# A change to a kernel

A Trainium2 kernel in raw Bass. Each change is traced through the code before it is run; then its result is given, and at the end why.

## The inputs

From the reference program:

~~~python
D_MODEL = 1024
BATCH = 1
SEQ = 512
DEPTH = 2
N_MIXERS = 3
EXPAND = 2
D_INNER = EXPAND * D_MODEL
GLA_HEADS = 4
GLA_DK = D_MODEL // GLA_HEADS
GLA_DV = D_INNER // GLA_HEADS
GLA_RANK = 16
GLA_GATE_NORM = 16.0
GLA_CHUNK = 64
DSA_HEADS = 16
DSA_HEAD_DIM = D_INNER // DSA_HEADS
IDX_HEADS = 8
IDX_DIM = 64
TOPK_MAX = 256
Q_BLOCK = 128
ATTN_SCALE = DSA_HEAD_DIM ** -0.5
INDEX_SCALE = (IDX_HEADS ** -0.5) * (IDX_DIM ** -0.5)
CONV_WIDTH = 31
ROPE_THETA = 500000.0
DSA_ROT_DIM = DSA_HEAD_DIM // 4
IDX_ROT_DIM = IDX_DIM // 4
PLE_DIM = 256
ALPHA = (2 * DEPTH) ** 0.25
BETA = (8 * DEPTH) ** -0.25
NORM_EPS = 1e-5
GLA_IN = 2 * GLA_HEADS * GLA_DK + 2 * D_INNER + GLA_RANK
DSA_IN = 2 * D_INNER + 2 * DSA_HEAD_DIM + IDX_HEADS * IDX_DIM + IDX_DIM + IDX_HEADS
CONV_IN = 3 * D_INNER
DEPTH_2 = 1
N_GROUPS = 5
HEAD_DIM = 64
GROUP_HEADS = 4
GROUP_W = GROUP_HEADS * HEAD_DIM
MIX_W = N_GROUPS * GROUP_W
N_MEM = 256
CHUNK = 128
CONV_K = 4
RWKV_DECAY_RANK = 16
EPS = 1e-6
def setup_inputs(seed=0):
    out = dict(first_inputs(seed))
    for name, value in second_inputs(seed + 1).items():
        if name != "x":
            out[name + "_2"] = value
    return out
def setup_inputs(seed=0):
    import zlib
    import numpy as np
    out = dict(_drawn_inputs(seed))
    spreads = {}
    factors = {'gla_b_a': 5.111,
     'gla_gn_g': 8.0,
     'sgu_norm_g_2': 24.543,
     'sgu_b_2': 11.357,
     'fox_q_g_2': 8.0,
     'fox_k_g_2': 8.0,
     'mlstm_conv_b_2': 24.234,
     'mlstm_i_b_2': 64.0,
     'mlstm_f_b_2': 39.76,
     'rwkv_w2_2': 7.352,
     'rwkv_a0_2': 6.832,
     'rwkv_k_k_2': 200.0,
     'rwkv_k_a_2': 3.127,
     'rwkv_ln_g_2': 9.198,
     'mem_norm_g_2': 8.0,
     'mem_q_g_2': 8.0,
     'mem_k_g_2': 8.0,
     'mlstm_out_g_2': 6.084}
    for name, (base, spread) in spreads.items():
        noise = np.random.default_rng([zlib.crc32(name.encode()), seed]).standard_normal(out[name].shape)
        drawn = base * np.exp(spread * noise) if base else spread * noise
        out[name] = jnp.asarray(drawn.astype(out[name].dtype))
    for name, factor in factors.items():
        out[name] = (out[name] * factor).astype(out[name].dtype)
    return out
~~~

## The kernel

This version passes the check below. Parts that the changes do not touch are left out, as marked.

~~~python
from contextlib import ExitStack
import numpy as np
import concourse.bass as bass
from concourse import mybir
from concourse.alu_op_type import AluOpType as ALU
F32 = mybir.dt.float32
F32R = mybir.dt.float32r
I32 = mybir.dt.int32
U32 = mybir.dt.uint32
ACT = mybir.ActivationFunctionType
AX = mybir.AxisListType.X
P = 128
# ... lines 13 to 15 left out
KD = D // P
DI = 2048
KI = DI // P
# ... lines 19 to 32 left out
        self.past = {}
# ... lines 34 to 59 left out
class Program:
# ... lines 61 to 63 left out
        self.sem = Semaphores(nc, self.ctx)
# ... lines 65 to 76 left out
        self.w_high_made, self.w_low_made = (self.ctx.enter_context(self.nc.semaphore(n)) for n in ("w_high_made", "w_low_made"))
# ... lines 78 to 97 left out
    def add_rows(self, w, tiles, a, b):
        sources, at = [], 0
        for first, last in tiles:
# ... lines 101 to 143 left out
    def split_low(self, pool, upto=None, parts=1, halved=None):
        while self.lows < self.highs and (upto is None or self.splits[self.lows] < upto):
            i, n = self.lows, self.splits[self.lows]
            _, k, cols, _, _ = self.chunks[n]
            pool.wait_ge(self.w_high_made, i + 1)
            low, whole, high = (self.slot(w, m % RING, k, cols) for w, m in ((self.w_low, i), (self.w_ring, n), (self.w_high, i)))
            steps = 2 if n == halved else parts
            for a in range(steps):
                if a and n == halved:
                    ins.then_inc(self.sem["half_low"], self.sem.add("half_low", 1))
                part = slice(a * k // steps, (a + 1) * k // steps)
                ins = self.nc.gpsimd.tensor_tensor(low[:, part], whole[:, part], high[:, part].bitcast(F32), ALU.subtract)
            ins.then_inc(self.w_low_made, 1)
            self.lows += 1
    def chunk(self, pe, n, half_low=None):
        _, k, cols, split, landed = self.chunks[n]
        if half_low is not None:
            pe.wait_ge(*half_low)
            return [self.slot(w, split % RING, k, cols) for w in (self.w_high, self.w_low)]
        if split is None:
            pe.wait_ge(self.w_landed[n % RING], landed)
            return self.slot(self.w_ring, n % RING, k, cols)
        pe.wait_ge(self.w_low_made, split + 1)
        return [self.slot(w, split % RING, k, cols) for w in (self.w_high, self.w_low)]
# ... lines 168 to 176 left out
    sem, past, add = g.sem, g.sem.past, g.sem.add
# ... lines 178 to 187 left out
    sem, past, add = g.sem, g.sem.past, g.sem.add
# ... lines 189 to 193 left out
    sem, past, add = g.sem, g.sem.past, g.sem.add
# ... lines 195 to 204 left out
def split_feature_major_pe(g, pe, before, src, nk, nt, banks, ks=None):
    sem, past, add = g.sem, g.sem.past, g.sem.add
# ... lines 207 to 213 left out
def split_feature_major_act(g, act, before, dst, nk, banks, scale=None, ks=None):
    sem, past, add = g.sem, g.sem.past, g.sem.add
# ... lines 216 to 219 left out
def split_feature_major_dve(g, dve, before, dst, nk, banks, scale=None, ks=None):
    sem, past, add = g.sem, g.sem.past, g.sem.add
# ... lines 222 to 226 left out
def phase_load(g):
    nc, t, ps = g.nc, g.t, g.ps
    NFQ = HALF + IDX_HALF
    sem, past, count, add = g.sem, g.sem.past, g.sem.count, g.sem.add
# ... lines 231 to 234 left out
    with ExitStack() as stack:
# ... lines 236 to 243 left out
        both = g.sb(stack, "both", [P, 2, NT, NFQ])
# ... lines 245 to 248 left out
        if block:
# ... lines 250 to 353 left out
            def _(pool):
# ... lines 355 to 369 left out
                g.split_low(pool)
# ... lines 371 to 396 left out
    g.sem.end_phase(barrier=False)
def phase_gla(g, mix_a, mix_b, gT, first):
    nc, t = g.nc, g.t
    sem, past, count, add = g.sem, g.sem.past, g.sem.count, g.sem.add
# ... lines 401 to 404 left out
    with ExitStack() as stack:
# ... lines 406 to 429 left out
        ps = g.ps
# ... lines 431 to 448 left out
        if block:
            @block.tensor
            def _(pe):
# ... lines 452 to 465 left out
                for c in range(4):
                    for half in range(HALVES):
                        opening = c == 0 and half == 0
                        if opening:
                            pe.wait_ge(*g.first_low)
                            w = [g.slot(part, 0, KD, CHUNK) for part in (g.w_high, g.w_low)]
                        else:
                            w = g.chunk(pe, c_v + HALVES * c + half)
                        done = "v_ready" if half == HALVES - 1 else "v_half"
                        for j in range(NT):
# ... lines 476 to 478 left out
                            if opening:
# ... lines 480 to 482 left out
                            for k in range(KD):
                                if opening and j == 0 and k == KD // 2:
# ... lines 485 to 489 left out
                        if opening:
# ... lines 491 to 528 left out
                for n in range(2 * NF):
                    if n % 2 == 0:
                        w = g.chunk(pe, c_q + n // 2)
# ... lines 532 to 545 left out
                for c in range(4):
                    for half in range(HALVES):
                        w = g.chunk(pe, c_z + HALVES * c + half)
                        done = "z_ready" if half == HALVES - 1 else "z_half"
                        for j in range(NT):
# ... lines 551 to 557 left out
                            if c and half == 1:
# ... lines 559 to 561 left out
                                split_feature_major_pe(g, pe, 0, v_tok, KI, NT, [0, 1, 2, 3], [4 * (c - 1) + j])
# ... lines 563 to 565 left out
                def last_turns(pe):
                    pe.wait_ge(*gated)
                    for k in range(KI - 4, KI):
                        for j in range(NT):
                            ins = nc.tensor.transpose(ps[:, 4 + k % 4, j * P:(j + 1) * P], v_tok[:, j, k * P:(k + 1) * P], g.ident[:])
                        ins.then_inc(turned_whole, 1)
                g.last_turns = last_turns
                g.gT_made = sem["turned_low"], past["turned_low"]
            @block.scalar
            def _(act):
# ... lines 576 to 647 left out
                for n in range(16):
# ... lines 649 to 654 left out
                    if n >= 4:
                        split_feature_major_act(g, act, 0, gT, KI, [0, 1, 2, 3], scale=g.col("gla_gn_g"), ks=[n - 4])
                    if n % 4 == 3:
                        g.split_high(act, c_z + n // 2 + 3)
                split_feature_major_act(g, act, 0, gT, KI, [4, 5, 6, 7], scale=g.col("gla_gn_g"), ks=range(KI - 4, KI))
            @block.vector
            def _(dve):
# ... lines 662 to 738 left out
                for n in range(16):
# ... lines 740 to 745 left out
                    if n >= 4:
                        split_feature_major_dve(g, dve, 0, gT, KI, [0, 1, 2, 3], scale=g.col("gla_gn_g"), ks=[n - 4])
                split_feature_major_dve(g, dve, 0, gT, KI, [4, 5, 6, 7], scale=g.col("gla_gn_g"), ks=range(KI - 4, KI))
            @block.gpsimd
            def _(pool):
                g.split_low(pool)
# ... lines 752 to 755 left out
    g.sem.end_phase(barrier=False)
def turn_token_tile_pe(g, pe, seen, src, j, banks):
    sem, past, add = g.sem, g.sem.past, g.sem.add
    for half, bank in enumerate(banks):
# ... lines 760 to 764 left out
    sem, past, add = g.sem, g.sem.past, g.sem.add
    for half, bank in enumerate(banks):
# ... lines 767 to 770 left out
    sem, past, add = g.sem, g.sem.past, g.sem.add
    for half, bank in enumerate(banks):
        dve.wait_ge(sem["turned_high"], past["turned_high"] + seen + half + 1)
        at = slice(half * KD // 2, (half + 1) * KD // 2), slice(j * P, (j + 1) * P)
        g.nc.vector.tensor_tensor(dst[1][:, at[0], at[1]], g.ps[:, bank, :].rearrange("p (k t) -> p k t", t=P), dst[0][:, at[0], at[1]].bitcast(F32),
                                  ALU.subtract).then_inc(sem["turned_low"], add("turned_low", 1))
def phase_post(g, layer, gT, first, then_norm, gT_at):
    nc, t = g.nc, g.t
    sem, past, count, add = g.sem, g.sem.past, g.sem.count, g.sem.add
    NH = D // COLS
    KP = 2
    HALVES = COLS // CHUNK
    LAST = NH * HALVES - 1
    ps = g.ps
    end = first + 2 * D // CHUNK + D // CHUNK
    gates = first + 2 * NH * HALVES
    x_from = t["x"][0].rearrange("(j p) d -> p j d", p=P) if layer == 0 else g.x_dram
    normed_banks = lambda j: (2 * (j % 2), 2 * (j % 2) + 1)
    final_banks = lambda j: (j, NT + j)
    with ExitStack() as stack:
        x = r = g.sb(stack, f"x{layer}", [P, NT, D])
        scaled = g.alias(f"x_scaled{layer}", [P, NT, D], F32, gT_at)
        early_ple = [(0, 0), (0, 1), (0, 2), (0, 3), (1, 0), (1, 1)]
        ple_bank = lambda u: NT + 1 + u // 2
        ple = g.alias(f"ple{layer}", [P, len(early_ple), COLS], F32, gT_at + 4 * NT * D)
        w_ple = g.sb(stack, f"w_ple{layer}", [P, KP, D])
        gain = g.sb(stack, f"gain{layer}", [P, D])
        shift = g.sb(stack, f"shift{layer}", [P, D])
        p_tok = g.sb(stack, f"p_tok{layer}", [P, NT, KP * P])
        next_gain = p_tok[:].rearrange("p j a -> p (j a)")
        pT = g.sb(stack, f"pT{layer}", [P, KP, T])
        gate = g.sb(stack, f"gate{layer}", [P, 2, COLS])
        stats = g.sb(stack, f"stats{layer}", [P, NT, NH, 6])
        moments = g.sb(stack, f"moments{layer}", [P, NT, 2])
        rstd = g.sb(stack, f"rstd_x{layer}", [P, NT])
        sumsq = g.sb(stack, f"sumsq_x{layer}", [P, NH, NT])
        block = g.block
        gT_made, gT_count = g.gT_made
        gT_done = gT_made, gT_count + KI
        last_turns = g.last_turns
        if block:
            @block.tensor
            def _(pe):
                def part(w, n, c, j):
                    cols = slice((n % HALVES) * CHUNK, (n % HALVES + 1) * CHUNK)
                    for k in range(KD):
# ... lines 817 to 834 stand in the diff
                        to_feature_major_pe(g, pe, (0, 0), p_tok, KP, NT, [6, 7])
                def normed(j):
                    if j == 0:
                        pe.wait_ge(sem["y_added"], past["y_added"] + NT)
                    elif j >= 2:
                        pe.wait_ge(sem["turned_low"], past["turned_low"] + 2 * (j - 1))
                    pe.wait_ge(sem["normed"], past["normed"] + j + 1)
                    turn_token_tile_pe(g, pe, 2 * j, r, j, normed_banks(j))
                wa = g.chunk(pe, first + 2 * LAST)
                for j in range(NT - 1):
                    part(wa, LAST, 0, j)
                wb = g.chunk(pe, first + 2 * LAST + 1)
                part(wb, LAST, 1, 0).then_inc(sem["y_last"], add("y_last", 1))
                part(wb, LAST, 1, 1).then_inc(sem["y_last"], add("y_last", 1))
                part(wa, LAST, 0, NT - 1).then_inc(sem["y_last_half"], add("y_last_half", 1))
                g.release("y_last_half")
                part(wb, LAST, 1, 2).then_inc(sem["y_last"], add("y_last", 1))
                normed(0)
                part(wb, LAST, 1, 3).then_inc(sem["y_last"], add("y_last", 1))
                g.release("y_last")
                normed(1)
                pe.wait_ge(sem["w_ple_landed"], past["w_ple_landed"] + 16)
                def embed(bank, n, j):
                    for k in range(KP):
                        ins = g.product(ps[:, bank, :], pT[:, k, j * P:(j + 1) * P], w_ple[:, k, n * COLS:(n + 1) * COLS], k == 0, k == KP - 1)
                    return ins
                def embed_early(u):
                    if u % 2 == 0:
                        pe.wait_ge(sem["y_added"], past["y_added"] + NT + ple_bank(u) - NT + 1)
                    else:
                        pe.wait_ge(sem["ple_copied"], past["ple_copied"] + u)
                    embed(ple_bank(u), *early_ple[u]).then_inc(sem["ple_early"], add("ple_early", 1))
                embed_early(0)
                turned_whole, turned_low = sem["turned_whole"], (sem["turned_low"], past["turned_low"] + 2 * NT)
                x_made = (sem["x_scaled"], past["x_scaled"]) if then_norm else (sem["x_added"], past["x_added"] + (NH - 1) * NT)
                add("turned_whole", 2 * NT)
                def final(pe, j):
                    pe.wait_ge(x_made[0], x_made[1] + j + 1)
                    for half, bank in enumerate(final_banks(j)):
                        for k in range(KD // 2):
                            at = (half * KD // 2 + k) * P
                            ins = nc.tensor.transpose(ps[:, bank, k * P:(k + 1) * P], (scaled if then_norm else x)[:, j, at:at + P], g.ident[:])
                        ins.then_inc(turned_whole, 1)
# ... lines 878 to 880 left out
                for n in range(NH):
                    for half in range(HALVES):
                        first_chunk = n == 0 and half == 0
                        w = g.chunk(pe, gates + HALVES * n + half, (sem["half_low"], past["half_low"] + 1) if first_chunk else None)
                        done = "gate_ready" if half == HALVES - 1 else "gate_half"
                        for j in range(NT):
# ... lines 887 to 895 left out
                            for k in range(KD):
                                if first_chunk and j == 0 and k == KD // 2:
                                    w = g.chunk(pe, gates)
# ... lines 899 to 1082 left out
            def _(pool):
                g.split_low(pool, gates + 1, halved=gates)
                pool.wait_ge(sem["normed"], past["normed"] + NT)
                g.split_low(pool)
# ... lines 1087 to 1098 left out
    g.sem.end_phase(barrier=False)
# ... lines 1100 to 1111 left out
def phase_dsa(g, qT, zT, gT, first):
    nc, t, ps = g.nc, g.t, g.ps
    sem, past, count, add = g.sem, g.sem.past, g.sem.count, g.sem.add
    IT = IDX_HEADS * IDX_DIM // P
    with ExitStack() as stack:
# ... lines 1117 to 1158 left out
        if block:
            @block.tensor
            def _(pe):
                w = g.chunk(pe, c_kv)
# ... lines 1163 to 1174 left out
                for i in range(IT):
                    if i % PER == 0:
                        w = g.chunk(pe, c_qi + i // PER)
# ... lines 1178 to 1182 left out
                w = g.chunk(pe, c_ki)
# ... lines 1184 to 1187 left out
                chunk = [None]
                def project(n, ks=range(KD)):
                    if n == 0 and 0 in ks:
                        chunk[0] = g.chunk(pe, c_heads, (sem["half_low"], past["half_low"] + 1))
                    elif n == 0:
                        chunk[0] = g.chunk(pe, c_heads)
                    elif n % PER == 0 and 0 in ks:
                        chunk[0] = g.chunk(pe, c_heads + n // PER)
                    w = chunk[0]
# ... lines 1197 to 1477 left out
            def _(pool):
# ... lines 1479 to 1494 left out
                def project(n):
                    if n % PER == PER - 1:
                        g.split_low(pool, c_heads + n // PER + 1 + RING)
                def turn_query(h):
                    turn(qT[0:R, h, :], R, "q_rotated")
                g.split_low(pool, c_heads + RING, halved=c_heads)
# ... lines 1501 to 1510 left out
                g.split_low(pool)
# ... lines 1512 to 1514 left out
    g.gT_made = sem["head_low"], past["head_low"]
    g.last_turns = lambda pe: None
    g.sem.end_phase(barrier=False)
# ... lines 1518 to 1535 left out
SECOND_CHUNKS = {"uA": [(A0, A0 + GW)], "vA": [(A0 + GW, A0 + 2 * GW)],
# ... lines 1537 to 1539 left out
                 "zA": [(A0 + 2 * GW, B0)], "zB": [(B0 + 3 * GW + GH, C0)],
# ... lines 1541 to 1544 left out
def phase_project(g, s, first):
    nc, t, ps = g.nc, g.t, g.ps
    sem, past, count, add = g.sem, g.sem.past, g.sem.count, g.sem.add
    w2 = {name: i for i, name in enumerate(SECOND_CHUNKS)}
    c_in = first
    end = first + len(w2)
    tiles = []
    def tok(c, col, width, engine, what):
        tiles.extend((w2[c], col, width, j, engine, what) for j in range(NT))
    def fm(c, col, n, engine, what, width=P):
        tiles.extend((w2[c], col + i * width, width, None, engine, (what, i)) for i in range(n))
# ... lines 1556 to 1560 left out
    fm("zA", 0, 2, "act", "zA")
    tiles.insert(-1, (w2["zA"], 0, 0, None, "dve", ("gates_turned", 0)))
# ... lines 1563 to 1572 left out
    for i, tile in enumerate(tiles):
        nth.append(sum(x[4] == tile[4] for x in tiles[:i + 1]))
    NB = 6
    with ExitStack() as stack:
        per = D // T
        mem = s.mixT[:, 2:2 + MT * per, :].rearrange("p (j k) n -> p j (k n)", j=MT)
        memT = s.memT
        msq = s.mixT[:, 4 * MT:4 * MT + per, :].rearrange("p a n -> p (a n)")
        gatesT = s.low[0:GATES, :]
        scaled_tiles = [what for _, _, _, _, _, what in tiles if what[0] in ("small", "qC", "kC", "rD", "kD", "vD", "zD")]
        shift_tile = {"rD": 0, "kD": 2, "vD": 4, "zD": 6}
        taps, mus = g.col("conv_w"), g.col("mus")
        keep = g.sb(stack, "keep", [P, 9])
        NG = 4 * GH
        heads_from = 5 * NT
        x = s.heads[:, :, 1:5, :]
        sq = [s.mixT[:, 4 * MT + half, :].rearrange("p (a d) -> p a d", d=GW) for half in range(2)]
        ss = s.head_ss
        mss = g.sb(stack, "mss", [P, MT])
        la = g.sb(stack, "log_abs", [P, NT, 2 * GH])
        lg = g.sb(stack, "log_gates", [P, NT, 2 * GH])
        nth_of = {what: nth[i] for i, (_, _, _, _, _, what) in enumerate(tiles)}
        sgu_turns, sgu_masks = 22, 24
        logs, cums, cum_copies = 30, 33, 34
        a_turns, a_rows, mu_turns, mu_copies = 35, 36, 37, 38
        gatings, gate_steps, gated_turns, gates_out = 39, 41, 42, 44
        mem_turns = 45
        low_tanh = 3 + [what for _, _, _, _, _, what in tiles].index(("small", 0))
        conv_silus = 3 + [what for _, _, _, _, _, what in tiles].index(("kC", 1))
        block = g.block
        final_turn, tile_ready, x_saved = g.final_turn, g.tile_ready, g.x_saved
        if block:
            @block.tensor
            def _(pe):
                def turn_memory(k):
                    if k == 0:
                        pe.wait_ge(sem["mem_scaled"], past["mem_scaled"] + MT)
                    if k < 2:
                        pe.wait_ge(sem["y_gated"], past["y_gated"] + k + 1)
                    else:
                        done = "memT_by_dve" if k % 2 else "memT_by_act"
                        pe.wait_ge(sem[done], past[done] + k // 2)
                    for jj in range(MT):
# ... lines 1616 to 1623 stand in the diff
                        final_turn(pe, i + 1)
                    if i < NT:
                        tile_ready(pe, i)
                    if i >= NB:
                        pe.wait_ge(sem["projected_by_" + tiles[i - NB][4]], past["projected_by_" + tiles[i - NB][4]] + nth[i - NB])
                    if what[0] == "gates_turned":
                        pe.wait_ge(sem["projected_by_dve"], past["projected_by_dve"] + nth_of[("small", 0)])
# ... lines 1631 to 1636 stand in the diff
                            ins = g.split_product(ps[:, i % NB, 0:width], columns(g.xT, k, slice(j * P, (j + 1) * P)), columns(w, k, slice(col, col + width)), k == 0, k == KD - 1)
                    ins.then_inc(sem["projected"], add("projected", 1))
                    if i + 1 == len(tiles) or tiles[i + 1][0] != c:
                        g.release("projected")
                    if i == sgu_turns:
                        pe.wait_ge(sem["w_sgu_landed"], past["w_sgu_landed"] + 16)
                        for h in range(GH):
                            ins = nc.tensor.transpose(ps[:, 6, h * P:(h + 1) * P], s.w_sgu[:, h, :], g.ident[:])
                        ins.then_inc(sem["w_sgu_turned"], add("w_sgu_turned", 1))
                    elif i == cums:
                        pe.wait_ge(sem["log_gates"], past["log_gates"] + 1)
                        for jj in range(NT):
                            for ii in range(jj + 1):
                                ins = g.product(ps[:, 7, jj * 2 * GH:(jj + 1) * 2 * GH], (g.ones if ii < jj else g.not_before)[:], lg[:, ii, :], ii == 0, ii == jj, check=False)
                        ins.then_inc(sem["cum_ready"], add("cum_ready", 1))
                    elif i == a_turns:
                        pe.wait_ge(sem["a_made"], past["a_made"] + 1)
                        for jj in range(NT):
                            ins = nc.tensor.transpose(ps[0:GH, 6, jj * P:(jj + 1) * P], s.a_tok[:, jj, :], g.ident[:])
                        ins.then_inc(sem["a_turned"], add("a_turned", 1))
                    elif i == mu_turns:
                        pe.wait_ge(sem["cum_copied"], past["cum_copied"] + 1)
                        pe.wait_ge(sem["mu_row"], past["mu_row"] + 1)
                        for jj in range(NT):
                            ins = nc.tensor.transpose(ps[:, 7, jj * GH:(jj + 1) * GH], s.mu_row[:, jj * P:(jj + 1) * P], g.ident[0:GH, 0:GH])
                        ins.then_inc(sem["mu_turned"], add("mu_turned", 1))
                    elif i == gatings:
                        pe.wait_ge(sem["mu_copied"], past["mu_copied"] + 1)
                        pe.wait_ge(sem["w_sgu_masked"], past["w_sgu_masked"] + 1)
                        pe.wait_ge(sem["cum_copied"], past["cum_copied"] + 1)
                        pe.wait_ge(sem["head_gained"], past["head_gained"] + NT)
                        for jj in range(NT):
                            for h in range(GH):
                                ins = g.product(ps[:, 6 + jj // 2, (jj % 2) * GW + h * HD:(jj % 2) * GW + (h + 1) * HD], s.w_sgu[:, h, :], s.heads[:, jj, 1, h * HD:(h + 1) * HD])
                        ins.then_inc(sem["sgu_mixed"], add("sgu_mixed", 1))
                    elif i == gated_turns:
                        pe.wait_ge(sem["sgu_y"], past["sgu_y"] + GH)
                        to_gated(g, pe, s.heads[:, :, 0, :], [6, 7])
                    elif mem_turns <= i < mem_turns + KD:
                        turn_memory(i - mem_turns)
            @block.scalar
            def _(act):
# ... lines 1679 to 1689 left out
                g.split_high(act, c_in + RING)
                last = 0
                for i, (c, col, width, j, engine, what) in enumerate(tiles):
                    if c != last:
                        g.split_high(act, c_in + c + RING)
# ... lines 1695 to 1749 left out
                    else:
                        tile = {"zA": 0, "zB": 2, "zC": 4, "zM": 6}[what[0]] + what[1]
# ... lines 1752 to 1756 left out
            def _(dve):
# ... lines 1758 to 1785 left out
                def branch_step(i):
                    if i == sgu_masks:
                        dve.wait_ge(sem["w_sgu_turned"], past["w_sgu_turned"] + 1)
                        nc.vector.tensor_tensor(s.w_sgu[:], ps[:, 6, :].rearrange("p (h t) -> p h t", h=GH),
                                                g.not_before[:].unsqueeze(1).to_broadcast([P, GH, P]), ALU.mult).then_inc(sem["w_sgu_masked"], add("w_sgu_masked", 1))
                    elif i == logs + 1:
                        dve.wait_ge(sem["gate_ln"], past["gate_ln"] + 1)
                        nc.vector.scalar_tensor_tensor(out=lg[:], in0=s.gates[:, :, 0:2 * GH], scalar=0.0, in1=la[:],
                                                       op0=ALU.min, op1=ALU.subtract).then_inc(sem["log_gates"], add("log_gates", 1))
                    elif i == cum_copies:
                        dve.wait_ge(sem["cum_ready"], past["cum_ready"] + 1)
                        cum = ps[:, 7, 0:NT * 2 * GH].rearrange("p (j h) -> p j h", j=NT)
                        nc.vector.tensor_copy(s.cum[:], cum).then_inc(sem["cum_copied"], add("cum_copied", 1))
                        dve.wait_ge(sem["cum_copied"], past["cum_copied"] + 1)
                        nc.vector.tensor_tensor(s.a_tok[:], s.gates[:, :, 2 * GH:3 * GH], s.cum[:, :, GH:2 * GH], ALU.subtract).then_inc(sem["a_made"], add("a_made", 1))
                    elif i == a_rows:
                        dve.wait_ge(sem["a_turned"], past["a_turned"] + 1)
                        nc.vector.tensor_copy(s.a_row, ps[0:GH, 6, :]).then_inc(sem["a_row"], add("a_row", 1))
                        dve.wait_ge(sem["a_row"], past["a_row"] + 1)
                        nc.vector.tensor_tensor_scan(s.mu_row, s.a_row, s.a_row, 0.0, ALU.max, ALU.max).then_inc(sem["mu_row"], add("mu_row", 1))
                    elif i == mu_copies:
                        dve.wait_ge(sem["mu_turned"], past["mu_turned"] + 1)
                        nc.vector.tensor_copy(s.mu[:], ps[:, 7, 0:NT * GH].rearrange("p (j h) -> p j h", j=NT)).then_inc(sem["mu_copied"], add("mu_copied", 1))
                        dve.wait_ge(sem["mu_copied"], past["mu_copied"] + 1)
                        nc.vector.tensor_tensor(s.floor[:], s.mu[:], s.cum[:, :, GH:2 * GH], ALU.add).then_inc(sem["m_made"], add("m_made", 1))
                    elif i == gate_steps:
                        dve.wait_ge(sem["sgu_mixed"], past["sgu_mixed"] + 1)
                        for h in range(GH):
                            u = s.heads[:, :, 0, h * HD:(h + 1) * HD]
                            mixed = ps[:, 6:8, :].rearrange("p b (j d) -> p (b j) d", j=2)[:, :, h * HD:(h + 1) * HD]
                            nc.vector.scalar_tensor_tensor(out=u, in0=mixed, scalar=g.col("sgu_b")[:, h:h + 1], in1=u, op0=ALU.add, op1=ALU.mult).then_inc(sem["sgu_y"], add("sgu_y", 1))
                    elif i == gates_out:
                        dve.wait_ge(sem["projected_by_act"], past["projected_by_act"] + nth_of[("zA", 1)])
                        gate_turned(g, dve, s, 0, 0, [6, 7])
                        for first, last in s.fox_keys:
                            n = last - first
                            keys = s.fox_key(first, last)
                            nc.vector.tensor_copy(keys[:, :, :, 0:HD], s.heads[:, :, 3, first * HD:last * HD].rearrange("p j (h d) -> p j h d", d=HD)).then_inc(sem["keys_made"], add("keys_made", 1))
                            nc.vector.tensor_scalar(keys[:, :, :, HD:HD + 1], s.cum[:, :, first:last].unsqueeze(3), -1.0, None, ALU.mult).then_inc(sem["keys_made"], add("keys_made", 1))
                    k = i - mem_turns - 1
                    if 0 <= k < KD and k % 2 == 1:
                        dve.wait_ge(sem["mem_in_turned"], past["mem_in_turned"] + k + 1)
                        nc.vector.tensor_scalar(memT[:, k, :], ps[:, 6 + k % 2, 0:N_MEM], g.col("mem_norm_g_2")[:, k:k + 1], None, ALU.mult).then_inc(sem["memT_by_dve"], add("memT_by_dve", 1))
# ... lines 1829 to 1836 stand in the diff
                    if i == 2 * NT:
                        dve.wait_ge(*x_saved)
                    dve.wait_ge(sem["projected"], past["projected"] + i + 1)
                    done = "projected_by_dve"
                    part = "projected_part"
                    if what == "qB":
                        nc.vector.tensor_copy(s.heads[:, j, 2, :], src[:, 0:GW]).then_inc(sem[done], add(done, 1))
                    elif what == "kB":
                        nc.vector.tensor_copy(s.heads[:, j, 3, :], src[:, 0:GW]).then_inc(sem[done], add(done, 1))
                    elif what == "vB":
                        nc.vector.tensor_copy(s.vB[:, j, :], src[:, 0:GW]).then_inc(sem[done], add(done, 1))
                    elif what[0] == "small":
                        dve.wait_ge(sem["scaled"], past["scaled"] + scaled_tiles.index(what) + 1)
                        nc.vector.scalar_tensor_tensor(out=s.low[0:SMALL, 1:], in0=src[0:SMALL, 0:T - 1], scalar=mus[0:SMALL, 8:9], in1=s.low[0:SMALL, 1:],
                                                       op0=ALU.mult, op1=ALU.add).then_inc(sem[done], add(done, 1))
                    elif what[0] == "gates_turned":
                        dve.wait_ge(sem["gate_bias_landed"], past["gate_bias_landed"] + 48)
                        nc.vector.tensor_tensor(s.gates[:], src[:, 0:NT * GATES].rearrange("p (j a) -> p j a", j=NT),
                                                s.gate_bias[:].unsqueeze(1).to_broadcast([P, NT, GATES]), ALU.add).then_inc(sem[done], add(done, 1))
                    elif what == "vC":
                        nc.vector.tensor_copy(s.vC[:, j, :, 0:HD], src[:, 0:GW].rearrange("p (h d) -> p h d", h=GH)).then_inc(sem[done], add(done, 1))
                    elif what == "qM":
                        nc.vector.tensor_copy(s.heads[:, j, 4, :], src[:, 0:GW]).then_inc(sem[done], add(done, 1))
                    elif what[0] in ("qC", "kC"):
                        tile = 2 * int(what[0] == "kC") + what[1]
                        dve.wait_ge(sem["scaled"], past["scaled"] + scaled_tiles.index(what) + 1)
                        for lag in range(1, CONV_K):
                            tap = (CONV_K - 1 - lag) * 4 + tile
                            if lag > 1:
                                dve.wait_ge(sem["convolved"], past["convolved"] + (CONV_K - 2) * tile + lag - 1)
                            ins = nc.vector.scalar_tensor_tensor(out=s.qkT[:, tile, lag:], in0=src[:, 0:T - lag], scalar=taps[:, tap:tap + 1], in1=s.qkT[:, tile, lag:],
                                                                 op0=ALU.mult, op1=ALU.add)
                            if lag < CONV_K - 1:
                                ins.then_inc(sem["convolved"], add("convolved", 1))
                        ins.then_inc(sem[done], add(done, 1))
                    else:
                        tile = shift_tile[what[0]] + what[1]
                        dve.wait_ge(sem["scaled"], past["scaled"] + scaled_tiles.index(what) + 1)
                        nc.vector.scalar_tensor_tensor(out=s.raw[:, tile, 1:], in0=src[:, 0:T - 1], scalar=mus[:, tile:tile + 1], in1=s.raw[:, tile, 1:],
                                                       op0=ALU.mult, op1=ALU.add).then_inc(sem[done], add(done, 1))
# ... lines 1877 to 1883 stand in the diff
                for i, name in enumerate(("fox_f_b_2", "mlstm_f_b_2", "mlstm_i_b_2")):
                    sp.dma_start(s.gate_bias[:, i * GH:(i + 1) * GH], t[name].to_broadcast([P, GH])).then_inc(sem["gate_bias_landed"], add("gate_bias_landed", 16))
                for i, name in ((0, "sgu_norm_g_2"), (6, "rwkv_ln_g_2")):
                    sp.dma_start(s.gains[:, i, :], t[name].to_broadcast([P, GW])).then_inc(sem["gains_landed"], add("gains_landed", 16))
                for i, name in ((1, "fox_q_g_2"), (2, "fox_k_g_2"), (3, "mem_q_g_2"), (4, "mem_k_g_2")):
                    sp.dma_start(s.gains[:, i, :].rearrange("p (h d) -> p h d", h=GH), t[name].unsqueeze(1).to_broadcast([P, GH, HD])).then_inc(sem["gains_landed"], add("gains_landed", 16))
                g.load_chunks(sp, first + 2 * RING)
                sp.dma_start(s.w_sgu[:], t["sgu_w_2"][0].rearrange("g t s -> t g s")).then_inc(sem["w_sgu_landed"], add("w_sgu_landed", 16))
                sp.dma_start(s.w2[W_ROWS, :], t["rwkv_w2_2"][0]).then_inc(sem["low_rank_landed"], add("low_rank_landed", 16))
                sp.dma_start(s.w2[A_ROWS, :], t["rwkv_a2_2"][0]).then_inc(sem["low_rank_landed"], add("low_rank_landed", 16))
                g.load_chunks(sp)
    g.projected = {name: (sem[name], count[name]) for name in ("projected", "projected_by_act", "projected_by_dve", "memT_by_act", "memT_by_dve", "keys_made", "head_gained", "y_gated", "mu_row", "m_made", "low_tanh", "conv_silu", "a_made", "low_rank_landed", "pads")}
    g.sem.end_phase(barrier=False)
def to_gated(g, pe, y, banks, name="y"):
    sem, add = g.sem, g.sem.add
    for i in range(2):
        for j in range(NT):
            ins = g.nc.tensor.transpose(g.ps[:, banks[i], j * P:(j + 1) * P], y[:, j, i * P:(i + 1) * P], g.ident[:])
        ins.then_inc(sem[name + "_turned"], add(name + "_turned", 1))
def gate_turned(g, dve, s, mix_tile, z_tile, banks, name="y", gain=None):
    sem, past, add = g.sem, g.sem.past, g.sem.add
    for i in range(2):
        dve.wait_ge(sem[name + "_turned"], past[name + "_turned"] + i + 1)
        out, z = s.mixT[:, mix_tile + i, :], s.zT[:, z_tile + i, :]
        if gain is None:
            ins = g.nc.vector.tensor_tensor(out, g.ps[:, banks[i], :], z, ALU.mult)
        else:
            ins = g.nc.vector.scalar_tensor_tensor(out=out, in0=g.ps[:, banks[i], :], scalar=gain[:, i:i + 1], in1=z, op0=ALU.mult, op1=ALU.mult)
        ins.then_inc(sem[name + "_gated"], add(name + "_gated", 1))
def phase_fox(g, s, mem_chunk):
    nc, t, ps = g.nc, g.t, g.ps
    sem, past, count, add = g.sem, g.sem.past, g.sem.count, g.sem.add
    K = HD + 1
    PAIRS = GH // 2
    with ExitStack() as stack:
        prob = g.room[:, 0].rearrange("p (b j) n -> p b j n", b=2)
        probT = g.room[:, 1, 0:NT]
        qT = g.room[0:K, 1, NT:NT + GH]
        keys_room = g.sb(stack, "fox_kT", [P, GH, T])
        kT, kk_spread = keys_room[0:K], keys_room[:, 0:PAIRS, :]
        bias = g.sb(stack, "fox_bias", [P, T])
        peak = g.sb(stack, "fox_peak", [P, GH * NT])
# ... lines 1926 to 1934 left out
        if block:
            @block.tensor
            def _(pe):
                chunk = [None]
                def memory_product(n):
# ... lines 1940 to 1943 left out
                    if n % 4 == 0:
                        chunk[0] = g.chunk(pe, mem_chunk + half)
                    for k in range(part * KD // 2, (part + 1) * KD // 2):
                        ins = g.product(ps[:, 6 + half, j * GW:(j + 1) * GW], s.memT[:, k, j * P:(j + 1) * P], chunk[0][:, k, :], k == 0, k == KD - 1)
# ... lines 1948 to 2004 left out
                def low_product(i, bank, rows):
                    g.product(ps[:, bank, :], s.w2[rows, i * P:(i + 1) * P], s.low[rows, :]).then_inc(sem["low_in"], add("low_in", 1))
# ... lines 2007 to 2223 left out
def phase_branches(g, s):
    nc, t, ps = g.nc, g.t, g.ps
    sem, past, count, add = g.sem, g.sem.past, g.sem.count, g.sem.add
    PAIRS = GH // 2
    W = HD + 1
    with ExitStack() as stack:
# ... lines 2230 to 2255 left out
        if block:
            @block.tensor
            def _(pe):
# ... lines 2259 to 2271 left out
                def scores(p, tiles):
                    if tiles[0]:
                        pe.wait_ge(sem["weighted"], past["weighted"] + score_past(p, tiles[0], 0))
# ... lines 2275 to 2279 left out
                    for i in tiles:
# ... lines 2281 to 2387 left out
                    act.wait_ge(sem["before"], past["before"] + 1)
# ... lines 2389 to 2453 left out
            def _(dve):
# ... lines 2455 to 2468 left out
                def weighted(p, tiles):
                    for i in tiles:
# ... lines 2471 to 2507 left out
                    nc.vector.tensor_tensor(s.decay[:], s.log_decay[:], s.decay[:], ALU.subtract).then_inc(sem["before"], add("before", 1))
# ... lines 2509 to 2576 left out
    g.sem.end_phase(barrier=False)
def phase_rwkv(g, s, w_out):
    nc, t, ps = g.nc, g.t, g.ps
    sem, past, count, add = g.sem, g.sem.past, g.sem.count, g.sem.add
# ... lines 2581 to 2583 left out
    with ExitStack() as stack:
# ... lines 2585 to 2632 left out
        def _(pe):
# ... lines 2634 to 2754 left out
            chunk = [None]
            def early_out(u, parts=(0, 1)):
                c, j = early_units[u]
                if 0 in parts:
                    if j == 0:
                        chunk[0] = g.chunk(pe, w_out + c)
# ... lines 2761 to 2767 left out
                for i, k in enumerate(early_tiles):
                    if i // half not in parts:
                        continue
                    ins = g.split_product(ps[:, early_bank(u), 0:CHUNK], columns(s.mix_parts, k, slice(j * P, (j + 1) * P)), columns(chunk[0], i),
# ... lines 2772 to 2815 left out
            w = g.chunk(pe, w_out + D // CHUNK)
# ... lines 2817 to 2827 left out
        def _(act):
# ... lines 2829 to 2832 left out
            def mix_high(tiles):
                nc.scalar.activation(s.mix_parts[0][:, tiles, :], s.mixT[:, tiles, :], ACT.Copy).then_inc(sem["mix_high"], add("mix_high", 1))
# ... lines 2835 to 2881 left out
        def _(pool):
# ... lines 2883 to 2885 left out
            for i, tiles in enumerate(early):
                pool.wait_ge(sem["mix_high"], past["mix_high"] + i + 1)
                for k in range(tiles.start, tiles.stop):
                    mix_low(k)
                if i == 1:
                    g.split_low(pool, w_out + 1, 4)
            pool.wait_ge(sem["U_ready"], past["U_ready"] + NT)
            g.split_low(pool, w_out + D // CHUNK)
            pool.wait_ge(sem["y_final"], past["y_final"] + NT)
            g.split_low(pool)
# ... lines 2896 to 3036 left out
def second_block(g, first):
# ... lines 3038 to 3040 left out
    with ExitStack() as kept:
# ... lines 3042 to 3047 left out
        s.w2 = new("w2", [P, GW])
# ... lines 3049 to 3087 left out
def build(nc, t, out, upto=99, dump=None):
    g = Program(nc, t, out)
    with g.ctx:
# ... lines 3091 to 3095 left out
        g.ident, g.ones, g.not_before, g.after, g.same64, g.not_before64, g.after64 = (sb(name, [P, P]) for name in names)
# ... lines 3097 to 3108 left out
        g.ps = g.ctx.enter_context(nc.psum_tensor("ps", [P, 8, COLS], F32))
# ... lines 3110 to 3171 left out
        with ExitStack() as stack:
            mix_at = g.address()
            mix_a, mix_b = (g.sb(stack, f"mix_{n}", [P, KI, T]) for n in "ab")
            gT = [g.alias(f"gT_{part}", [P, KI, T], F32R, mix_at + 4 * KI * T * i) for i, part in enumerate(("high", "low"))]
# ... lines 3176 to 3207 left out
~~~

## The check

Each version is built for the chip and then run in the instruction-level simulator with its race detector on. The run must end, and the outputs must be finite and agree with the reference within bounds. A version can fail by a data race, a semaphore race, a deadlock, NaN or inf, wrong values, a read of memory that it has not written, or a refusal by the build. The simulator fills memory that was never written with NaN and refuses most reads of bytes that still belong to an earlier tile.

## Change 1, to the kernel above

~~~diff
--- before.py
+++ after.py
@@ -817,18 +817,20 @@
                         ins = g.split_product(ps[:, n // HALVES * NT + j, cols], columns(gT, c * KD + k, slice(j * P, (j + 1) * P)), columns(w, k),
                                               c == 0 and k == 0, c == 1 and k == KD - 1)
                     return ins
-                pe.wait_ge(gT_made, gT_count + KI - 4)
                 for n in range(LAST):
                     if n == HALVES:
                         pe.wait_ge(sem["turned_by_act"], past["turned_by_act"] + KP // 2)
                         pe.wait_ge(sem["turned_by_dve"], past["turned_by_dve"] + KP // 2)
                     for c in range(2):
                         if n == 0 and c == 1:
-                            last_turns(pe)
                             pe.wait_ge(*gT_done)
                         w = g.chunk(pe, first + 2 * n + c)
                         for j in range(NT):
+                            if n == 0 and c == 0:
+                                pe.wait_ge(gT_made, gT_count + KI - 8 + j + 1)
                             part(w, n, c, j).then_inc(sem["y_part"], add("y_part", 1))
+                            if n == 0 and c == 0 and j == 1:
+                                last_turns(pe)
                         g.release("y_part")
                     if n == 0:
                         pe.wait_ge(sem["p_landed"], past["p_landed"] + 16)
@@ -1616,8 +1618,10 @@
                         ins = nc.tensor.transpose(ps[:, 6 + k % 2, jj * P:(jj + 1) * P], mem[:, jj, k * P:(k + 1) * P], g.ident[:])
                     ins.then_inc(sem["mem_in_turned"], add("mem_in_turned", 1))
                 for i, (c, col, width, j, engine, what) in enumerate(tiles):
-                    if i == 0 or c != tiles[i - 1][0]:
-                        w = g.chunk(pe, c_in + c)
+                    opening = i == 0 or c != tiles[i - 1][0]
+                    halved = opening and c == w2["zA"]
+                    if opening:
+                        w = g.chunk(pe, c_in + c, (sem["half_low"], past["half_low"] + 1) if halved else None)
                     if i == 0:
                         final_turn(pe, 0)
                     if i < NT - 1:
@@ -1631,6 +1635,8 @@
                         for j in range(NT):
                             ins = nc.tensor.transpose(ps[:, i % NB, j * GATES:(j + 1) * GATES], gatesT[:, j * P:(j + 1) * P], g.ident[0:GATES, 0:GATES])
                     for k in range(KD if width else 0):
+                        if halved and k == KD // 2:
+                            w = g.chunk(pe, c_in + c)
                         if j is None:
                             ins = g.split_product(ps[0:width, i % NB, :], columns(w, k, slice(col, col + width)), columns(g.xT, k), k == 0, k == KD - 1)
                         else:
@@ -1829,8 +1835,11 @@
                 for i, (c, col, width, j, engine, what) in enumerate(tiles):
                     if i == 2 * NT + 2:
                         norm_memory()
+                    if i == cum_copies:
+                        branch_step(i)
                     norm_heads(i - heads_from)
-                    branch_step(i)
+                    if i != cum_copies:
+                        branch_step(i)
                     if engine != "dve":
                         continue
                     src = ps[:, i % NB, :]
@@ -1877,7 +1886,7 @@
                 dve.wait_ge(sem["low_rank_landed"], past["low_rank_landed"] + 32)
             @block.gpsimd
             def _(pool):
-                g.split_low(pool)
+                g.split_low(pool, halved=c_in + w2["zA"])
             @block.sync
             def _(sp):
                 sp.dma_start(mem[:], t["mem_2"][0].rearrange("(j p) d -> p j d", p=P)).then_inc(sem["mem_landed"], add("mem_landed", 16))
~~~

### Trace

1. Diff order.
- phase_post, PE: one wait `gT_count + KI - 4` becomes a wait of `KI - 8 + j + 1` per token tile j, for n = 0, c = 0. `last_turns(pe)` moves from before c = 1 to after j = 1. Banks 0 to 7, gT high and low, `turned_low` (or `head_low`) and `turned_whole` are touched.
- phase_project, PE: the first tile of chunk zA waits on `half_low`, then at k = 4 on `w_low_made`.
- phase_project, DVE: at i = 34 `branch_step` runs before `norm_heads(14)`.
- phase_project, Pool: `split_low` gets `halved=c_in + w2["zA"]`.

2. What does the opening product in phase_post read? `part` uses `columns(gT, c * KD + k, ...)`. With KD = 8 and c = 0 that is feature tiles 0 to 7. The waits are 16 - 8 + 0 + 1 = 9, then 10, 11, 12. After the GLA phase, DVE writes low tiles one per call, `ks=[n - 4]` for n = 4..15, giving tiles 0..11 in order. At count 9 tiles 0..8 have low parts. The subtraction needs the high part too, as `turn_token_tile`'s counterpart shows with `dst[0]`. Tiles 0..7 are whole before the first read.

3. Does part j overwrite a bank still being read? Its output is `ps[:, n // HALVES * NT + j, cols]`, bank j for n = 0. Transposes of tiles 0..11 were given banks [0, 1, 2, 3] with `[4 * (c - 1) + j]`; `last_turns` uses `4 + k % 4` against readers given [4, 5, 6, 7], so the mapping is k % 4. The last users of banks 0..3 are therefore tiles 8, 9, 10, 11.
- j = 0: bank 0, last reader tile 8, count 9.
- j = 1: bank 1, tile 9, count 10.
- j = 2: bank 2, tile 10, count 11.
- j = 3: bank 3, tile 11, count 12.

Each count is the exact evacuation of the bank written. DVE may be reading bank 1 while PE writes bank 0; the Trainium skill's PSUM page puts collisions at bank × quadrant, so separate banks are clean. The ACT copy of the same bank precedes the subtraction, which takes the high part as operand.

4. Is `last_turns` safe earlier? It used to run after count 12; now only count 10 and `pe.wait_ge(*gated)` precede it. It reads v_tok feature tiles 12..15 and writes banks 4..7. The gating of those features is DVE's n = 12..15. Count 10 alone covers n = 13, so everything hangs on the value of `gated`, which is bound in lines left out. It is the wait placed for exactly these tiles, and the earlier transposes of group c - 1 have their own wait in left-out lines 559 to 561. Reading z out of banks 4..7 precedes the gated product. On the printed name it closes, with the bound value unseen.

5. Can the new order hang? PE holds at count 9. Tile 8 needs its transpose, issued in the c = 3, half = 1 loop of phase_gla, and DVE step n = 12, whose z product PE has also issued. Counts 11 and 12 need n = 14 and 15, again with all PE inputs issued. `last_turns` waits for gatings that DVE performs before tile 11's subtraction, and ACT and DVE take tiles 12..15 only after tile 11. `gT_done` at 16 comes after `last_turns`. No cycle appears, and the `turned_whole` order, tiles 0..11 then 12..15, is unchanged.

6. The same code follows phase_dsa, with `g.gT_made = sem["head_low"], past["head_low"]` and an empty `last_turns`. Heads are 128 wide, so one head is one feature tile and count 9 again covers tiles 0..7. Which PSUM banks heads 8..11 occupy is in left-out lines. Formerly count 12 guarded all of banks 0..3; now bank 0 is written at count 9. If head 9's output sat in bank 0 with no other PE wait, a race would follow. This is the one place the printed lines do not decide.

7. Does the halved chunk in phase_project match between Pool and PE? Pool: for n == halved, `steps = 2`; on a = 1 the first half's instruction gets `half_low` +1, and the second half's gets `w_low_made` +1. PE waits `past["half_low"] + 1` and gets high and low slots. It then uses k = 0..3; slice `0 : k // 2` of 8 is 0..3. At k = 4 `g.chunk(pe, c_in + c)` waits `split + 1`. High is ready, since Pool itself waited `w_high_made` before the first half. The second half's writes go to k = 4..7, disjoint from what PE reads early.

8. Is `halved` true for exactly one tile? zA yields two tiles, with the width-0 gates tile inserted between them by `tiles.insert(-1, ...)`. Only the first has a different chunk before it. Its width is 128, so the k loop runs and the full wait happens. Tile zA 1 has `opening` False and keeps w.

9. Could zA's low part be made before this phase, so that `half_low` never rises? The while loop covers lows up to `self.highs`. Highs start here with `g.split_high(act, c_in + RING)`, then `c_in + c + RING` as c advances. uA, vA and further chunks on lines left out precede zA, and vA, qB, kB, qM must be projected around `heads_from` = 20. zA is deep in the list. RING is not printed, but a high slot for it before any project release would need a ring that long. The `half_low` count from phase_post or phase_dsa is in `past`; Pool is its sole incrementer.

10. Does the DVE swap starve anyone? At i = 34 DVE waits `cum_ready`, issued by PE after tile 33. That needs `log_gates`, made at DVE step 31, and bank release of tile 27, handled at DVE i = 27 or by ACT. Chunk highs for tile 33 are split by ACT at an earlier boundary. `norm_heads(14)` would have to feed one of these; its body is left out, but step 14 is placed at i = 34, after all of them. PE's `gatings` at 39 waits separately on `head_gained`. The swapped step touches bank 7, s.cum and s.a_tok, against heads and their statistics; `a_tok` still waits on `cum_copied`.

11. New operands: none change dtype or engine, and no space is added. `w2` and `c_in` exist before use.

12. Weighing: no printed line gives a fault. The riskiest new access is the write of bank j before count 12; after GLA, `pe.wait_ge(gT_made, gT_count + KI - 8 + j + 1)` closes it exactly. Residual risk lies in DSA's head banks and the unseen value of `gated`, where a failure would be a data race. A pass is forecast.

Verdict before the run: it passes the check (chance of passing: 82 in 100).

### Result

The version passed the check.

## Why change 1 passed

A near version failed with a data race:

~~~text
PsumBankConflict: PSUM bank conflict (core 0): PE WRITE(ps) and the earlier Activation READ(ps) both use PSUM bank 0, partitions 0-31, and nothing orders them: the earlier instruction is Activation instruction #192 and engine PE is only synchronized with Activation instructions through #190.
Prior Instruction I-2972 : ACT Activation wait:S[turned_whole_2]>=9 out=[dt.float32r@gT_high_325_set+4096:[[8192, 128], [1, 512]]] in=[dt.float32@ps_set:[[4096, 128], [1, 512]], 0, dt.float32@cols_set+8:[[128, 128], [1, 1]], 0] func=ActivationFunctionType.Copy  update:S[turned_high_2]++1
[cut]
~~~

From that version to this one (the hunks that bear on the fault; 4 others are left out):

~~~diff
--- before.py
+++ after.py
@@ -818,5 +818,4 @@
                                               c == 0 and k == 0, c == 1 and k == KD - 1)
                     return ins
-                pe.wait_ge(gT_made, gT_count + KD)
                 for n in range(LAST):
                     if n == HALVES:
@@ -828,4 +827,6 @@
                         w = g.chunk(pe, first + 2 * n + c)
                         for j in range(NT):
+                            if n == 0 and c == 0:
+                                pe.wait_ge(gT_made, gT_count + KI - 8 + j + 1)
                             part(w, n, c, j).then_inc(sem["y_part"], add("y_part", 1))
                             if n == 0 and c == 0 and j == 1:
~~~

The easiest place to break is the opening product of `phase_post`, which now starts while gT is still being made. Its operands are only tiles 0 to 7, but its outputs go to banks 0 to 3, which tiles 8 to 11 are still leaving. `pe.wait_ge(gT_made, gT_count + KI - 8 + j + 1)` gives 9, 10, 11, 12 for j = 0..3, so bank j is written only after tile 8 + j has been evacuated.

The near version had one wait, `gT_count + KD` = 8. That covers the operands but not the banks. Its message names PE's write of bank 0 against the Activation read I-2972, which waits `turned_whole_2` >= 9 and writes gT high at +4096 = 8 × 512, so tile 8. PE was synchronized only through Activation #190, and that read is #192.

The deciding rule comes from the message, and the Trainium skill's PSUM page agrees: two engines on one bank and quadrant must be ordered, even at other data. Counting the low part also covers the Activation read if the subtraction follows the high copy. That wait is in left-out lines here and printed for `turned_high` in the token-tile helper.

On a chip. No chip run of this version is shown, and a pass in the simulator leaves that open.

The trace in hindsight. The forecast was right. Step 3 decided it: it paired banks 0..3 with tiles 8..11 and counts 9..12, the pairing the near version lacked.

Step 6 is false in "This is the one place the printed lines do not decide": step 4 rested on the unseen value of `gated`, and step 10 on the unseen body of `norm_heads`. Steps 2 and 3 took the order of high copy before subtraction from a sibling helper. Step 9 guessed at RING.

The pass settles, for the simulator only, the banks after `phase_dsa`, `gated`, the `half_low` handover and the DVE swap.

To carry over. When a matmul is started earlier on a shorter wait, check that the count covers the last reader of each PSUM bank it writes, as well as the operands it reads.
